# Overlapping the hand-over of token tile 0 with the end of the PLE phase: order of the ScalarE and VectorE work between the gate, the residual add and the x-transpose splits

A Trainium2 kernel in raw Bass, reviewed for correctness before it was run.

## The reference

~~~python
import math
import jax, jax.numpy as jnp
from jax import lax
import numpy as np
D_MODEL = 1024
BATCH = 1
SEQ = 256
DEPTH = 2
N_MIXERS = 2
D_PLE = 256
D_FF = 2816
GLA_HEADS = 4
GLA_DK = D_MODEL // 2 // GLA_HEADS
GLA_DV = D_MODEL // GLA_HEADS
GLA_KEY = GLA_HEADS * GLA_DK
GLA_VAL = GLA_HEADS * GLA_DV
GLA_GATE_RANK = 16
GLA_TAU = 16.0
GLA_CHUNK = 64
GLA_IN = 2 * GLA_KEY + 2 * GLA_VAL + GLA_GATE_RANK
LRU_WIDTH = (D_MODEL * 3) // 2
LRU_BLOCKS = 6
LRU_BLOCK_DIM = LRU_WIDTH // LRU_BLOCKS
LRU_CONV = 4
LRU_C = 8.0
DN_ALPHA = (2.0 * DEPTH) ** 0.25
DN_BETA = (8.0 * DEPTH) ** -0.25
LN_EPS = 1e-5
N_GLA = (DEPTH + 1) // 2
N_LRU = DEPTH // 2
kernel_name = "hybrid_gla_rglru_macaron_deepnorm"
def layer_norm(x, g, b):
    xf = x.astype(jnp.float32)
    mu = jnp.mean(xf, axis=-1, keepdims=True)
    var = jnp.mean(jnp.square(xf - mu), axis=-1, keepdims=True)
    return ((xf - mu) * lax.rsqrt(var + LN_EPS) * g + b).astype(x.dtype)
def swiglu(x, w_in, w_out):
    g, u = jnp.split(x @ w_in, 2, axis=-1)
    return (jax.nn.silu(g) * u) @ w_out
def gla_mixer(x, w_in, w_gate_up, b_gate, norm_g, w_out):
    B, S, _ = x.shape
    C = GLA_CHUNK
    nC = S // C
    proj = x @ w_in
    q, k, v, r, z = jnp.split(
        proj, [GLA_KEY, 2 * GLA_KEY, 2 * GLA_KEY + GLA_VAL, 2 * GLA_KEY + 2 * GLA_VAL], axis=-1)
    log_g = jax.nn.log_sigmoid((z @ w_gate_up + b_gate).astype(jnp.float32)) / GLA_TAU
    def heads(t, d):
        return t.astype(jnp.float32).reshape(B, nC, C, GLA_HEADS, d).transpose(1, 0, 3, 2, 4)
    qc = heads(q, GLA_DK) * (GLA_DK ** -0.5)
    kc = heads(k, GLA_DK)
    vc = heads(v, GLA_DV)
    gc = heads(log_g, GLA_DK)
    causal = jnp.tril(jnp.ones((C, C), dtype=bool))[:, :, None]
    def step(state, inp):
        q_, k_, v_, g_ = inp
        bcum = jnp.cumsum(g_, axis=2)
        o_inter = jnp.einsum('bhtk,bhkv->bhtv', q_ * jnp.exp(bcum), state)
        diff = bcum[:, :, :, None, :] - bcum[:, :, None, :, :]
        decay = jnp.exp(jnp.where(causal, diff, -jnp.inf))
        scores = jnp.einsum('bhtk,bhsk,bhtsk->bhts', q_, k_, decay)
        o = o_inter + jnp.einsum('bhts,bhsv->bhtv', scores, v_)
        b_last = bcum[:, :, -1:, :]
        new_state = (jnp.exp(b_last[:, :, 0, :])[..., None] * state
                     + jnp.einsum('bhsk,bhsv->bhkv', k_ * jnp.exp(b_last - bcum), v_))
        return new_state, o
    state0 = jnp.zeros((B, GLA_HEADS, GLA_DK, GLA_DV), jnp.float32)
    _, o = lax.scan(step, state0, (qc, kc, vc, gc))
    o = o.transpose(1, 0, 3, 2, 4).reshape(B, S, GLA_HEADS, GLA_DV)
    o = o * lax.rsqrt(jnp.mean(jnp.square(o), axis=-1, keepdims=True) + LN_EPS) * norm_g
    o = o.reshape(B, S, GLA_VAL) * jax.nn.silu(r.astype(jnp.float32))
    return (o.astype(x.dtype) @ w_out).astype(x.dtype)
def _lin_comb(c1, c2):
    a1, b1 = c1
    a2, b2 = c2
    return a1 * a2, a2 * b1 + b2
def rglru_mixer(x, w_in, conv_w, conv_b, w_a, b_a, w_i, b_i, lam, w_out):
    B, S, _ = x.shape
    xb, yb = jnp.split(x @ w_in, 2, axis=-1)
    xpad = jnp.pad(xb, ((0, 0), (LRU_CONV - 1, 0), (0, 0)))
    xc = conv_b + sum(xpad[:, j:j + S, :] * conv_w[j] for j in range(LRU_CONV))
    xh = xc.reshape(B, S, LRU_BLOCKS, LRU_BLOCK_DIM)
    r_gate = jax.nn.sigmoid((jnp.einsum('bsnd,nde->bsne', xh, w_a) + b_a).astype(jnp.float32))
    i_gate = jax.nn.sigmoid((jnp.einsum('bsnd,nde->bsne', xh, w_i) + b_i).astype(jnp.float32))
    r_gate = r_gate.reshape(B, S, LRU_WIDTH)
    i_gate = i_gate.reshape(B, S, LRU_WIDTH)
    log_a = -LRU_C * r_gate * jax.nn.softplus(-lam.astype(jnp.float32))
    a = jnp.exp(log_a)
    mult = jnp.sqrt(jnp.maximum(-jnp.expm1(2.0 * log_a), 0.0))
    bx = mult * (i_gate * xc.astype(jnp.float32))
    _, h = lax.associative_scan(_lin_comb, (a, bx), axis=1)
    y = h * jax.nn.gelu(yb.astype(jnp.float32))
    return (y.astype(x.dtype) @ w_out).astype(x.dtype)
def setup_inputs(seed: int = 0) -> dict:
    key = jax.random.key(seed)
    ks = jax.random.split(key, 24)
    f32 = jnp.float32
    def nrm(k, shape, scale):
        return jax.random.normal(k, shape, f32) * scale
    a0 = jax.random.uniform(ks[19], (N_LRU, LRU_WIDTH), f32, 0.9, 0.999) ** (1.0 / LRU_C)
    lru_lambda = jnp.log(a0) - jnp.log1p(-a0)
    return {
        "x": nrm(ks[0], (BATCH, SEQ, D_MODEL), 1.0),
        "p": nrm(ks[1], (DEPTH, BATCH, SEQ, D_PLE), 1.0),
        "ln_g": 1.0 + nrm(ks[2], (DEPTH, 3, D_MODEL), 0.02),
        "ln_b": nrm(ks[3], (DEPTH, 3, D_MODEL), 0.02),
        "ffn_w_in": nrm(ks[4], (DEPTH, 2, D_MODEL, 2 * D_FF), D_MODEL ** -0.5),
        "ffn_w_out": nrm(ks[5], (DEPTH, 2, D_FF, D_MODEL), DN_BETA * D_FF ** -0.5),
        "gla_w_in": nrm(ks[6], (N_GLA, D_MODEL, GLA_IN), D_MODEL ** -0.5),
        "gla_w_gate_up": nrm(ks[7], (N_GLA, GLA_GATE_RANK, GLA_KEY), GLA_GATE_RANK ** -0.5),
        "gla_b_gate": nrm(ks[8], (N_GLA, GLA_KEY), 0.1),
        "gla_norm_g": 1.0 + nrm(ks[9], (N_GLA, GLA_DV), 0.02),
        "gla_w_out": nrm(ks[10], (N_GLA, GLA_VAL, D_MODEL), DN_BETA * GLA_VAL ** -0.5),
        "lru_w_in": nrm(ks[11], (N_LRU, D_MODEL, 2 * LRU_WIDTH), D_MODEL ** -0.5),
        "lru_conv_w": nrm(ks[12], (N_LRU, LRU_CONV, LRU_WIDTH), LRU_CONV ** -0.5),
        "lru_conv_b": nrm(ks[13], (N_LRU, LRU_WIDTH), 0.02),
        "lru_w_a": nrm(ks[14], (N_LRU, LRU_BLOCKS, LRU_BLOCK_DIM, LRU_BLOCK_DIM), LRU_BLOCK_DIM ** -0.5),
        "lru_b_a": nrm(ks[15], (N_LRU, LRU_BLOCKS, LRU_BLOCK_DIM), 0.02),
        "lru_w_i": nrm(ks[16], (N_LRU, LRU_BLOCKS, LRU_BLOCK_DIM, LRU_BLOCK_DIM), LRU_BLOCK_DIM ** -0.5),
        "lru_b_i": nrm(ks[17], (N_LRU, LRU_BLOCKS, LRU_BLOCK_DIM), 0.02),
        "lru_lambda": lru_lambda,
        "lru_w_out": nrm(ks[18], (N_LRU, LRU_WIDTH, D_MODEL), DN_BETA * LRU_WIDTH ** -0.5),
        "ple_w_gate": nrm(ks[20], (DEPTH, D_MODEL, D_MODEL), D_MODEL ** -0.5),
        "ple_b_gate": nrm(ks[21], (DEPTH, D_MODEL), 0.02),
        "ple_w_proj": nrm(ks[22], (DEPTH, D_PLE, D_MODEL), DN_BETA * D_PLE ** -0.5),
    }
def reference(x, p, ln_g, ln_b, ffn_w_in, ffn_w_out, gla_w_in, gla_w_gate_up, gla_b_gate,
              gla_norm_g, gla_w_out, lru_w_in, lru_conv_w, lru_conv_b, lru_w_a, lru_b_a,
              lru_w_i, lru_b_i, lru_lambda, lru_w_out, ple_w_gate, ple_b_gate, ple_w_proj):
    for i in range(DEPTH):
        x = layer_norm(DN_ALPHA * x + 0.5 * swiglu(x, ffn_w_in[i, 0], ffn_w_out[i, 0]),
                       ln_g[i, 0], ln_b[i, 0])
        j = i // N_MIXERS
        if i % N_MIXERS == 0:
            mix = gla_mixer(x, gla_w_in[j], gla_w_gate_up[j], gla_b_gate[j],
                            gla_norm_g[j], gla_w_out[j])
        else:
            mix = rglru_mixer(x, lru_w_in[j], lru_conv_w[j], lru_conv_b[j], lru_w_a[j],
                              lru_b_a[j], lru_w_i[j], lru_b_i[j], lru_lambda[j], lru_w_out[j])
        x = layer_norm(DN_ALPHA * x + mix, ln_g[i, 1], ln_b[i, 1])
        x = layer_norm(DN_ALPHA * x + 0.5 * swiglu(x, ffn_w_in[i, 1], ffn_w_out[i, 1]),
                       ln_g[i, 2], ln_b[i, 2])
        gate = jax.nn.sigmoid(x @ ple_w_gate[i] + ple_b_gate[i])
        x = x + gate * (p[i] @ ple_w_proj[i])
    return x
_drawn_inputs = setup_inputs
def setup_inputs(seed=0):
    import zlib
    import numpy as np
    out = dict(_drawn_inputs(seed))
    spreads = {}
    factors = {'gla_w_gate_up': 2.98,
     'gla_b_gate': 7.034,
     'gla_norm_g': 26.401,
     'lru_conv_b': 3.261,
     'lru_b_a': 64.0,
     'lru_b_i': 56.319,
     'ple_b_gate': 8.0}
    for name, (base, spread) in spreads.items():
        noise = np.random.default_rng([zlib.crc32(name.encode()), seed]).standard_normal(out[name].shape)
        drawn = base * np.exp(spread * noise) if base else spread * noise
        out[name] = __import__('jax').numpy.asarray(drawn.astype(out[name].dtype))
    for name, factor in factors.items():
        out[name] = (out[name] * factor).astype(out[name].dtype)
    return out
~~~

## The kernel before

This version passed the check below.

Parts that the change does not touch are left out, as marked.

~~~python
from contextlib import ExitStack
import numpy as np
import concourse.bass as bass
from concourse import mybir
F32 = mybir.dt.float32
F32R = mybir.dt.float32r
U8 = mybir.dt.uint8
ALU = mybir.AluOpType
ACT = mybir.ActivationFunctionType
P = 128
T = 256
TT = T // P
D = 1024
KD = D // P
HALF = 512
HT = HALF // P
F = 2816
KF = F // P
CHUNKS = F // (HALF // 2)
DP = 256
HEADS = 4
DV = 256
LC = 64
LEVELS = 6
LRU_GROUPS = 3
LT = 4 * LRU_GROUPS
CONV = 4
UNITS = 4
RING = 4
CONV_STEPS = (CONV - 1) * HT
ALPHA = 4.0 ** 0.25
EPS = 1e-5
TAU = 16.0
LRU_C = 8.0
FFN_IN = 2 * CHUNKS
FFN_OUT = 2 * KF // UNITS
FFN = FFN_IN + FFN_OUT
GLA_OUT = 2 * KD // UNITS
GLA = 1 + 12 + GLA_OUT
LRU_OUT = 2 * LT // UNITS
LRU = 5 * LRU_GROUPS + LRU_OUT
CONV_AT = [0, 4, 9]
GELU_AT = [2, 7, 12]
GATES_AT = [6, 11, 14]
PLE = 5
SIZES = [FFN, GLA, FFN, PLE, FFN, LRU, FFN, PLE]
BASES = [sum(SIZES[:i]) for i in range(len(SIZES))]
PIECES = sum(SIZES)
C_BGATE = 0
C_NORMG = C_BGATE + HEADS
C_CONVW = C_NORMG + DV
C_CONVB = C_CONVW + LT * CONV
C_BA = C_CONVB + LT
C_BI = C_BA + LT
C_LAM = C_BI + LT
C_IDENT = C_LAM + LT
C_ALL = C_IDENT + P
def build(nc, stream, x_rows_d, xT_d, pT_d, row_params_d, params_d, masks_d, out, phases=8):
    ctx = ExitStack()
    with ctx:
        arena_at = nc.sbuf_base
        arena_at += -arena_at % 32
        KB = 1024
        ctx.enter_context(nc.sbuf_tensor("arena", [P, 196 * KB // 4], F32))
        def at(name, kb, shape, dt=F32):
            return nc.alloc_sbuf_tensor_at(name, [P] + shape, dt, offset=arena_at + kb * KB)
        def sb(name, shape, dt=F32):
            return ctx.enter_context(nc.sbuf_tensor(name, [P] + shape, dt))
        def sem(name):
            return ctx.enter_context(nc.semaphore(name))
# ... lines 71 to 123 left out
        ps = ctx.enter_context(nc.psum_tensor("ps", [P, 8, HALF], F32))
# ... lines 125 to 156 left out
        KINDS = ["ffn", "gla", "ffn", "ple", "ffn", "lru", "ffn", "ple"][:phases]
        n_pieces = BASES[phases] if phases < len(SIZES) else PIECES
        FFN_OF = {0: 0, 2: 1, 4: 2, 6: 3}
        LN_OF = {0: 0, 1: 1, 2: 2, 4: 3, 5: 4, 6: 5}
        PLE_OF = {3: 0, 7: 1}
        FIRST_OF = {2: 0, 4: 1, 5: 2, 6: 3}
        def f32(ap):
            return ap.bitcast(F32)
        def tok(t):
            return slice(t * P, (t + 1) * P)
        def half(h):
# ... lines 168 to 175 left out
        def _(sp):
# ... lines 177 to 196 left out
            for t in range(TT):
                sp.wait_ge(x_half_ready, 4 * (phases - 1) + 2 * (t + 1))
                sp.dma_start(out[tok(t), :], x_rows[:, t]).then_inc(out_landed, 16)
            sp.wait_ge(out_landed, 16 * TT)
        @block.tensor
        def _(pe):
# ... lines 203 to 218 left out
            def row_unit(slot, u, bank, k, t, x_hi, x_lo, first, last):
# ... lines 220 to 223 left out
                return pe.matmul(o, xl, w_hi[:, slot, u, :], start=False, stop=last)
            def feature_chunk(n, bank, x_hi=xT_hi, x_lo=xT_lo):
                for j in range(2):
                    piece_ready(n + j)
                    mm = feature_units((n + j) % RING, UNITS * j, range(UNITS), bank, x_hi, x_lo, j == 0, j == 1)
                    mm.then_inc(piece_used, 1)
            def turn_x(i, t, h):
                pe.wait_ge(x_half_ready, 4 * i + 2 * t + h + 1)
                for j in range(HT):
                    mm = pe.transpose(ps[:, 2 * t + h, tok(j)],
                                      x_rows[:, t, h * HALF + j * P:h * HALF + (j + 1) * P], ident)
                mm.then_inc(xT_psum, 1)
            def turn_o(t):
                pe.wait_ge(o_ready, HEADS * (t + 1))
# ... lines 238 to 242 left out
            def first_tiles(i, n, bank, tile_0_done):
                for t in range(TT):
                    if t == 0:
                        turn_x(i - 1, 0, 1)
                    for j in range(2):
                        x_ready(i, t, j)
                        piece_ready(n + j)
                        for u in range(UNITS):
                            if t == 0 and j == 1 and u == 3:
                                turn_x(i - 1, 1, 0)
                            mm = row_unit((n + j) % RING, u, bank + t, UNITS * j + u, t, xT_hi, xT_lo,
                                          j == 0 and u == 0, j == 1 and u == UNITS - 1)
                        if t == 1:
# ... lines 256 to 260 left out
            def first_chunk(i, n):
                if i == 0:
                    for j in range(2):
                        pe.wait_ge(xT_lo_ready, 2 * (j + 1))
                        for u in range(UNITS):
                            if j == 0 and u < UNITS - 1:
                                pe.wait_ge(first_lo, u + 1)
                            else:
                                piece_ready(n + j)
                            mm = feature_units(j, UNITS * j + u, [u], 0, xT_hi, xT_lo, j == 0, j == 1)
                        mm.then_inc(piece_used, 1)
                    return
                first_tiles(i, n, 4, first_psum)
                for t in range(TT):
                    pe.wait_ge(first_copied, 2 * FIRST_OF[i] + t + 1)
                    for m in range(HT):
                        mm = pe.transpose(ps[:, m // 2, (m % 2) * T + t * P:(m % 2) * T + (t + 1) * P],
                                          first_rows[:, t, m * P:(m + 1) * P], ident)
                mm.then_inc(first_turned, 1)
            def out_proj(i, n0, K, wait_k):
                units = 2 * K
                late = units - 2 * UNITS
                if K == KD:
                    for t in range(TT):
                        turn_o(t)
                        for q in range(late):
                            n = n0 + q // UNITS
                            if q % HT == 0:
                                piece_ready(n)
                                pe.wait_ge(oT_lo, 2 * t + q // HT + 1)
                            mm = row_unit(n % RING, q % UNITS, 4 + t, q, t, hT_hi, hT_lo, q == 0, q == K - 1)
                            if t == 1 and q % UNITS == UNITS - 1:
                                mm.then_inc(piece_used, 1)
                for q in range(late if K != KD else 0):
# ... lines 295 to 302 left out
                    if q % UNITS == UNITS - 1:
                        mm.then_inc(piece_used, 1)
                    elif q == K - 1 and K != LT:
                        mm.then_inc(half_done, 1)
                for t in range(TT):
                    for q in range(late, units):
# ... lines 309 to 316 left out
                        if t == 1 and q % UNITS == UNITS - 1:
                            mm.then_inc(piece_used, 1)
                        elif t == 0 and (q == units - 1 or K == LT and q % UNITS == UNITS - 1):
                            mm.then_inc(tile_done, 1)
            def ffn(i):
                f, n = FFN_OF[i], BASES[i]
                first_chunk(i, n)
                with pe.Fori(0, (CHUNKS - 1) // 2) as it:
                    for j in range(2):
                        pe.wait_ge(hidden_ready, 2 * it + (CHUNKS * f + j))
                        for jj in range(2):
                            m = 2 + 2 * j + jj
                            pe.wait_ge(lo_ready, 4 * it + (n + m + 1))
                            mm = feature_units((n + m) % RING, UNITS * jj, range(UNITS), 2 * ((1 + j) % 2), xT_hi,
                                               xT_lo, jj == 0, jj == 1)
                            mm.then_inc(piece_used, 1)
# ... lines 333 to 338 left out
            def ple(i):
# ... lines 340 to 348 left out
                for t in range(TT):
                    for j in range(2):
                        piece_ready(n + 3 + j)
                        for u in range(UNITS):
                            if t == 1 and j == 1 and u == 2 and i + 1 < len(KINDS):
                                turn_x(i, 0, 0)
                            mm = row_unit((n + 3 + j) % RING, u, 2 * t, UNITS * j + u, t, xT_hi, xT_lo,
                                          j == 0 and u == 0, j == 1 and u == UNITS - 1)
                        if t == 1:
# ... lines 358 to 360 left out
            def gla(i):
# ... lines 362 to 375 left out
                for k in range(KD):
                    o = ps[:, 4, 0:T]
                    wh, wl = (w[:, slot, k // HT, (k % HT) * P:(k % HT + 1) * P] for w in (w_hi, w_lo))
                    pe.matmul(o, wh, xT_hi[:, k], start=k == 0, stop=False)
                    pe.matmul(o, wh, xT_lo[:, k], start=False, stop=False)
                    mm = pe.matmul(o, wl, xT_hi[:, k], start=False, stop=k == KD - 1)
                mm.then_inc(z_psum, 1)
                for j in range(2):
                    piece_ready(n + 3 + j)
                    mm = feature_units((n + 3 + j) % RING, UNITS * j, range(UNITS), 2, xT_hi, xT_lo, j == 0, j == 1)
                    if j == 0:
                        gate_logits()
                mm.then_inc(piece_used, 1)
                feature_chunk(n + 5, 0)
                def rows_piece(m, bank):
                    j = (m - 7) % 2
                    piece_ready(n + m)
                    for u in range(UNITS):
                        for t in range(TT):
                            mm = row_unit((n + m) % RING, u, bank + t, UNITS * j + u, t, xT_hi, xT_lo,
                                          j == 0 and u == 0, j == 1 and u == UNITS - 1)
                    mm.then_inc(piece_used, 1)
# ... lines 398 to 476 left out
                                    wh, wl = (w[:, slot, 2 * b + gate, k * T + mt * P:k * T + (mt + 1) * P]
                                              for w in (w_hi, w_lo))
                                    pe.matmul(o, wh, xc_hi[:, 2 * b + k], start=k == 0 and mt == 0, stop=False,
                                              skip_group_check=True)
                                    pe.matmul(o, wh, xc_lo[:, 2 * b + k], start=False, stop=False,
                                              skip_group_check=True)
                                    mm = pe.matmul(o, wl, xc_hi[:, 2 * b + k], start=False, stop=k == 1,
                                                   skip_group_check=True)
                    mm.then_inc(piece_used, 1)
                first_chunk(i, n + CONV_AT[0])
                for g in range(LRU_GROUPS):
                    if g:
                        pe.wait_ge(gelu_ready, g)
                    feature_chunk(n + GELU_AT[g], 2)
                    if g + 1 < LRU_GROUPS:
                        pe.wait_ge(conv_ready, CONV_STEPS * (g + 1))
                        feature_chunk(n + CONV_AT[g + 1], 0)
                    gates(g)
                def wait_k(k):
                    if k == 0:
                        pe.wait_ge(i_ready, LT)
                    if k % 4 == 0:
                        pe.wait_ge(y_lo, k // 4 + 1)
                out_proj(i, n + 5 * LRU_GROUPS, LT, wait_k)
            pe.wait_ge(params_landed, 16)
            for i, kind in enumerate(KINDS):
                {"ffn": ffn, "gla": gla, "lru": lru, "ple": ple}[kind](i)
        @block.scalar
        def _(act):
            issued = [1]
            links = [0]
            def split_one(slot, landed, free):
                act.wait_ge(raw_landed[slot], landed)
                if free is not None:
                    act.wait_ge(piece_used, free)
                act.activation(w_hi[:, slot], raw[:, slot], ACT.Copy).then_inc(hi_ready, 1)
            def split_to(m):
                while issued[0] <= min(m, n_pieces - 1):
                    n = issued[0]
                    split_one(n % RING, 16 * (n // RING + (n % RING > 0)), n - RING + 1 if n >= RING else None)
                    issued[0] += 1
            def chain(ins):
                links[0] += 1
                ins.then_inc(act_chain, 1)
                act.wait_ge(act_chain, links[0])
            def x_parts(i):
                if i + 1 < len(KINDS):
                    for t in range(TT):
                        for h in range(2):
                            act.wait_ge(xT_psum, 4 * i + 2 * t + h + 1)
                            act.activation(xT_hi[:, HT * h:HT * (h + 1), tok(t)],
                                           ps[:, 2 * t + h, :].rearrange("p (j n) -> p j n", n=P), ACT.Copy
                                           ).then_inc(xT_hi_ready, 1)
            def out_split(i, n0, K):
                last = n0 + 2 * K // UNITS - 1
                split_to(last + 3)
                x_parts(i)
            def first_copy(i, n, between):
                if i:
                    act.wait_ge(first_psum, FIRST_OF[i] + 1)
                    act.activation(first_rows[:, 0], ps[:, 4, :], ACT.Copy).then_inc(first_copied, 1)
                    between()
                    act.wait_ge(piece_used, n + 2)
                    act.activation(first_rows[:, 1], ps[:, 5, :], ACT.Copy).then_inc(first_copied, 1)
            def ffn(i):
                f, n = FFN_OF[i], BASES[i]
                def chunk(par, before, after, c, silu_free):
                    before()
                    if i and silu_free is None:
                        act.wait_ge(first_turned, FIRST_OF[i] + 1)
                    else:
                        act.wait_ge(piece_used, 2 * c + (n + 2))
                    if silu_free is not None:
                        act.wait_ge(hidden_ready, silu_free)
                    act.activation(silu_t[:, par], ps[:, 2 * par, :], ACT.Silu).then_inc(silu_done, 1)
                    after()
                    act.wait_ge(hidden_ready, c + (CHUNKS * f + 1))
                    act.activation(hT_hi[:, bass.ds(2 * c, 2), :],
                                   hid_t[:, par].rearrange("p (k t) -> p k t", t=T), ACT.Copy).then_inc(hidden_hi, 1)
                split_to(n + 2)
                first_copy(i, n, lambda: split_to(n + 3))
                if f:
                    load_p(f)
                chunk(0, lambda: split_to(n + 3), lambda: split_to(n + 4), 0, None)
                with act.Fori(0, (CHUNKS - 1) // 2) as it:
                    for j in range(2):
                        def split(m):
                            split_one((n + m) % RING, 16 * it + 16 * ((n + m) // RING + ((n + m) % RING > 0)), 4 * it + (n + m - 3))
                        chunk((1 + j) % 2, lambda: split(5 + 2 * j), lambda: split(6 + 2 * j), 2 * it + (1 + j),
                              2 * it + (CHUNKS * f + j))
                issued[0] += 4 * ((CHUNKS - 1) // 2)
                out_split(i, n + FFN_IN, KF)
            def load_p(f):
                if f in (1, 3):
                    act.wait_ge(pT_landed, 16 * (f // 2 + 1))
                    if f == 3:
                        act.wait_ge(piece_used, BASES[3] + 3)
                    act.activation(pT_hi[:], pT[:], ACT.Copy).then_inc(pT_hi_ready, 1)
            def ple(i):
                l, n = PLE_OF[i], BASES[i]
                split_to(n + 3)
                for c in range(2):
                    for t in range(TT):
                        act.wait_ge(gate_ready, 4 * l + 2 * c + t + 1)
                        act.activation(ple_gate[:, c, t], ple_gate[:, c, t], ACT.Sigmoid).then_inc(sig_ready, 1)
                        if c == 0:
                            split_to(n + 4 + 2 * t)
                x_parts(i)
            def gla(i):
                n, ln = BASES[i], LN_OF[i]
                S = lambda m: split_to(n + m)
                def v_copy(c, bank):
                    act.wait_ge(piece_used, n + 2 + 7 * c)
                    act.activation(v_rows[:, :, half(c)], ps[:, bank:bank + 2, :], ACT.Copy).then_inc(v_copied, 1)
                S(3)
                v_copy(0, 6)
                S(4)
                act.wait_ge(z_psum, 1)
                act.activation(zT_hi[:], ps[:, 4, 0:T], ACT.Copy).then_inc(z_hi, 1)
                S(5)
                S(6)
                act.wait_ge(piece_used, n + 4)
                for h in range(HEADS):
                    act.activation(dec[0][:, h * T:(h + 1) * T], ps[:, 5 + h // 2, (h % 2) * T:(h % 2 + 1) * T], ACT.Abs,
                                   bias=small_in[:, C_BGATE + h:C_BGATE + h + 1]).then_inc(abs_done, 1)
                act.wait_ge(abs_done, HEADS)
                chain(act.activation(dec[0][:], dec[0][:], ACT.Exp, scale=-1.0))
                act.activation(dec[0][:], dec[0][:], ACT.Ln, bias=1.0).then_inc(softplus_ready, 1)
                S(7)
                act.wait_ge(piece_used, n + 5)
                act.activation(qT[:], ps[:, 2:4, :].rearrange("p a b -> p (a b)"), ACT.Copy,
                               scale=float(P) ** -0.5).then_inc(q_copied, 1)
                S(8)
                S(9)
                act.wait_ge(piece_used, n + 7)
                act.activation(kT[:], ps[:, 0:2, :].rearrange("p a b -> p (a b)"), ACT.Copy).then_inc(k_copied, 1)
                S(10)
                def decay_of(l):
                    act.wait_ge(d_ready, 2 * (l + 1))
                    act.activation(dec[l % 2][:], dec[l % 2][:], ACT.Exp, scale=1.0 / TAU).then_inc(e_ready, 1)
                def r_gate(c):
                    act.wait_ge(piece_used, n + 11 + 2 * c)
                    act.activation(r_rows[:, :, half(c)], ps[:, 2 * c:2 * c + 2, :], ACT.Silu).then_inc(r_silu, 1)
                decay_of(0)
                decay_of(1)
                S(11)
                v_copy(1, 2)
                decay_of(2)
                S(12)
                decay_of(3)
                S(13)
                decay_of(4)
                S(14)
# ... lines 630 to 640 left out
                act.activation(khat_rows[:].rearrange("p a b -> p (a b)"), ps[:, 0:2, :].rearrange("p a b -> p (a b)"),
                               ACT.Copy).then_inc(khat_copied, 1)
                act.wait_ge(kv_psum, 1)
                act.activation(state[0][:].rearrange("p a b -> p (a b)"), ps[:, 2:4, :].rearrange("p a b -> p (a b)"),
                               ACT.Copy).then_inc(state_ready, 1)
                for t, bank in ((0, 6), (1, 2)):
                    act.wait_ge(o_psum, t + 1)
# ... lines 648 to 652 left out
                for t, bank in ((0, 4), (1, 0)):
                    for h in range(2):
                        act.wait_ge(oT_psum, 2 * t + h + 1)
                        act.activation(hT_hi[:, HT * h:HT * (h + 1), tok(t)],
                                       ps[:, bank + h, :].rearrange("p (j n) -> p j n", n=P), ACT.Copy).then_inc(oT_hi, 1)
                out_split(i, n + 13, KD)
            def lru(i):
                n, ln = BASES[i], LN_OF[i]
                S = lambda m: split_to(n + m)
# ... lines 662 to 674 left out
                def xc_high(g):
                    act.wait_ge(conv_ready, CONV_STEPS * (g + 1))
                    if g:
                        act.wait_ge(piece_used, n + GATES_AT[g - 1] + 1)
                    act.activation(xc_hi[:], xc_T[g % 2][:], ACT.Copy).then_inc(xc_hi_ready, 1)
                def gelu(g):
                    act.wait_ge(piece_used, n + GELU_AT[g] + 2)
# ... lines 682 to 701 left out
                def y_high(g):
                    act.wait_ge(y_ready, g + 1)
                    act.activation(hT_hi[:, 4 * g:4 * (g + 1)], i_T[g % 2][:], ACT.Copy).then_inc(y_hi, 1)
                S(2)
                first_copy(i, n, lambda: S(3))
# ... lines 707 to 740 left out
            act.wait_ge(xT_landed, 16)
            act.activation(xT_hi[:, 0:HT], xT_in[:, 0:HT], ACT.Copy).then_inc(xT_hi_ready, 2)
            for u in range(UNITS):
                act.wait_ge(unit_landed[u], 16)
                act.activation(w_hi[:, 0, u], raw[:, 0, u], ACT.Copy
                               ).then_inc(first_hi if u < UNITS - 1 else hi_ready, 1)
            act.wait_ge(xT_second_landed, 16)
            act.activation(xT_hi[:, HT:], xT_in[:, HT:], ACT.Copy).then_inc(xT_hi_ready, 2)
            split_to(2)
            act.wait_ge(params_landed, 16)
# ... lines 751 to 755 left out
        def _(dve):
# ... lines 757 to 769 left out
            def add_residual(t, h, coef):
                chain(dve.scalar_tensor_tensor(out=u_rows[:, t, half(h)], in0=ps[:, 4 + 2 * h + t, :], scalar=coef,
                                               in1=x_rows[:, t, half(h)], op0=ALU.mult, op1=ALU.add))
                chain(dve.bn_stats(stats[:, t, h], u_rows[:, t, half(h)]))
            def x_low(i, t):
                for h in range(2 if i + 1 < len(KINDS) else 0):
                    dve.wait_ge(xT_hi_ready, 4 * (i + 1) + 2 * t + h + 1)
                    dst = (slice(None), slice(HT * h, HT * (h + 1)), tok(t))
                    dve.tensor_tensor(xT_lo[dst], ps[:, 2 * t + h, :].rearrange("p (j n) -> p j n", n=P),
                                      f32(xT_hi[dst]), ALU.subtract).then_inc(xT_lo_ready, 1)
            def out_norm(i, n0, K, coef):
                ln = LN_OF[i]
                last = n0 + 2 * K // UNITS - 1
                split_to(n0 + (K - 1) // UNITS + 3)
                if K == LT:
                    pass
                elif K % UNITS:
                    dve.wait_ge(half_done, ln // 3 * 2 + (ln % 3) // 2 + 1)
                else:
# ... lines 789 to 794 left out
                for t in range(TT):
# ... lines 796 to 808 left out
                    for h in range(2):
# ... lines 810 to 814 left out
                        dve.scalar_tensor_tensor(out=x_rows[:, t, half(h)], in0=u_rows[:, t, half(h)],
                                                 scalar=rstd[:, t, 1:2], in1=row_params[:, 1, half(h)],
                                                 op0=ALU.mult, op1=ALU.add).then_inc(x_half_ready, 1)
                    if t == 0:
                        x_low(i, 0)
                x_low(i, 1)
                split_to(last + 3)
            def ffn(i):
# ... lines 823 to 829 left out
                                      ).then_inc(hidden_ready, 1)
                    after()
                    dve.wait_ge(hidden_hi, c + (CHUNKS * f + 1))
                    dst = hT_lo[:, bass.ds(2 * c, 2), :]
                    dve.tensor_tensor(dst, hid_t[:, par].rearrange("p (k t) -> p k t", t=T),
                                      f32(hT_hi[:, bass.ds(2 * c, 2), :]), ALU.subtract).then_inc(hidden_lo, 1)
                split_to(n + 2)
                if f in (1, 3):
                    dve.wait_ge(pT_hi_ready, f // 2 + 1)
                    dve.tensor_tensor(pT_lo[:], pT[:], f32(pT_hi[:]), ALU.subtract).then_inc(pT_lo_ready, 1)
                chunk(0, lambda: split_to(n + 3), lambda: split_to(n + 4), 0, None)
                with dve.Fori(0, (CHUNKS - 1) // 2) as it:
                    for j in range(2):
                        def split(m):
                            split_one((n + m) % RING, 4 * it + (n + m + 1))
                        chunk((1 + j) % 2, lambda: split(5 + 2 * j), lambda: split(6 + 2 * j), 2 * it + (1 + j),
                              2 * it + (CHUNKS * f + j))
                issued[0] += 4 * ((CHUNKS - 1) // 2)
                if i == 0:
                    dve.wait_ge(x_landed, 16)
                out_norm(i, n + FFN_IN, KF, 0.5 / ALPHA)
            def ple(i):
                l, n = PLE_OF[i], BASES[i]
                split_to(n + 3)
                dve.wait_ge(row_params_landed, 16 * (i + 1))
                def biased(c, t):
                    if t == 0:
                        dve.wait_ge(gate_tile_done, 2 * l + c + 1)
                    else:
                        dve.wait_ge(piece_used, n + 2 + 3 * c)
                    dve.tensor_tensor(ple_gate[:, c, t], ps[:, 2 * t if c else 4 + t, :], row_params[:, 0, half(c)], ALU.add
                                      ).then_inc(gate_ready, 1)
                def add(c, t):
                    dve.wait_ge(sig_ready, 4 * l + 2 * c + t + 1)
                    chain(dve.tensor_tensor(ple_gate[:, c, t], ple_gate[:, c, t], ps[:, 2 * t + 1 if c else 6 + t, :], ALU.mult))
                    return dve.tensor_tensor(x_rows[:, t, half(c)], x_rows[:, t, half(c)], ple_gate[:, c, t], ALU.add)
                biased(0, 0)
                split_to(n + 4)
                biased(0, 1)
                dve.wait_ge(piece_used, n + 3)
                chain(add(0, 0))
                chain(add(0, 1))
                split_to(n + 5)
                biased(1, 0)
                add(1, 0).then_inc(x_half_ready, 2)
                split_to(n + 6)
                biased(1, 1)
                add(1, 1).then_inc(x_half_ready, 2)
                x_low(i, 0)
                x_low(i, 1)
            def gla(i):
                n, ln = BASES[i], LN_OF[i]
                S = lambda m: split_to(n + m)
                S(4)
                dve.wait_ge(z_hi, 1)
                dve.tensor_tensor(zT_lo[:], ps[:, 4, 0:T], f32(zT_hi[:]), ALU.subtract).then_inc(z_lo, 1)
                S(6)
                dve.wait_ge(abs_done, HEADS)
                for h in range(HEADS):
                    last = dve.tensor_scalar(dec[1][:, h * T:(h + 1) * T], ps[:, 5 + h // 2, (h % 2) * T:(h % 2 + 1) * T],
                                             small_in[:, C_BGATE + h:C_BGATE + h + 1], 0.0, ALU.add, ALU.min)
                    if h < HEADS - 1:
                        last.then_inc(dve_chain, 1)
                links[0] += HEADS - 1
                chain(last)
                S(7)
                dve.wait_ge(softplus_ready, 1)
                chain(dve.tensor_tensor(dec[1][:], dec[1][:], dec[0][:], ALU.subtract))
                dve.wait_ge(reset_set, 2)
                dve.tensor_tensor_scan(bcum[:], qk[0][:], dec[1][:], 0.0, ALU.mult, ALU.add).then_inc(b_ready, 1)
                S(9)
                def operands(l):
                    size = LC >> l
                    dve.wait_ge(e_ready, l + 1)
                    if l == 0:
                        dve.wait_ge(q_copied, 1)
                        dve.wait_ge(k_copied, 1)
                        dve.wait_ge(b_ready, 1)
                    if l >= 2:
                        dve.wait_ge(s_psum, l - 1)
                    for src, part in ((kT, slice(0, size // 2)), (qT, slice(size // 2, size))):
                        blocks = [a[:].rearrange("p (b s) -> p b s", s=size)[:, :, part] for a in (qk[l % 2], dec[l % 2], src)]
                        dve.tensor_tensor(*blocks, ALU.mult).then_inc(qk_ready, 1)
                def take(l):
                    dve.wait_ge(s_psum, l + 1)
                    bank = 4 + 2 * (l % 2)
                    dve.copy_predicated(scores[:], mask[:, l:l + 1, :].to_broadcast([P, 2 * HEADS, P]),
                                        ps[:, bank:bank + 2, :].rearrange("p a (b n) -> p (a b) n", n=P)
                                        ).then_inc(s_taken, 1)
                    dve.wait_ge(s_taken, l + 1)
                operands(0)
                S(10)
                for l in range(LEVELS + 1):
                    if l + 1 < LEVELS:
# ... lines 924 to 942 left out
                for c in (1, 2):
                    bank = 4 * (c - 1)
                    dve.wait_ge(kv_psum, c + 1)
                    for h in range(HEADS):
                        dve.scalar_tensor_tensor(out=state[c][:, h], in0=state[c - 1][:, h],
                                                 scalar=decay[:, h * 4 + c:h * 4 + c + 1],
                                                 in1=ps[:, bank + h // 2, (h % 2) * DV:(h % 2 + 1) * DV],
                                                 op0=ALU.mult, op1=ALU.add).then_inc(state_ready, 1)
                    if c == 1:
                        dve.wait_ge(state_ready, 1 + HEADS)
                dve.wait_ge(r_scaled, 1)
                for t, bank in ((0, 6), (1, 2)):
# ... lines 955 to 960 left out
                    for h in range(2):
                        dve.wait_ge(oT_hi, 2 * t + h + 1)
                        dst = (slice(None), slice(HT * h, HT * (h + 1)), tok(t))
                        dve.tensor_tensor(hT_lo[dst], ps[:, 4 - 4 * t + h, :].rearrange("p (j n) -> p j n", n=P),
                                          f32(hT_hi[dst]), ALU.subtract).then_inc(oT_lo, 1)
                out_norm(i, n + 13, KD, 1.0 / ALPHA)
            def lru(i):
                n, ln = BASES[i], LN_OF[i]
                S = lambda m: split_to(n + m)
                def taps(g):
                    dve.wait_ge(conv_init, 4 * (g + 1))
                    xc = xc_T[g % 2]
                    for back in range(1, CONV):
                        for j in range(4):
                            w = C_CONVW + (4 * g + j) * CONV + CONV - 1 - back
                            dve.scalar_tensor_tensor(out=xc[:, j, back:], in0=ps[:, j // 2, (j % 2) * T:(j % 2 + 1) * T - back],
                                                     scalar=small_in[:, w:w + 1], in1=xc[:, j, back:],
                                                     op0=ALU.mult, op1=ALU.add).then_inc(conv_ready, 1)
                        if back < CONV - 1:
                            dve.wait_ge(conv_ready, CONV_STEPS * g + HT * back)
                def xc_low(g):
                    dve.wait_ge(xc_hi_ready, g + 1)
# ... lines 983 to 990 left out
                def keep(g):
                    dve.wait_ge(th_ready, g + 1)
                    dve.wait_ge(a2_ready, g + 1)
                    chain(dve.scalar_tensor_tensor(out=m_T[:], in0=r_T[g % 2][:], scalar=1.0, in1=m_T[:],
                                                   op0=ALU.add, op1=ALU.mult))
                    dve.tensor_scalar(m_T[:], m_T[:], 0.0, None, ALU.max).then_inc(m2_ready, 1)
                def recurrence(g):
# ... lines 998 to 1001 left out
                    for j in range(4):
                        dve.tensor_tensor_scan(r_T[g % 2][:, j], a_T[:, j], i_T[g % 2][:, j], 0.0, ALU.mult, ALU.add).then_inc(h_ready, 1)
                    dve.wait_ge(h_ready, 4 * (g + 1))
                    dve.wait_ge(gelu_ready, g + 1)
# ... lines 1006 to 1036 left out
                out_norm(i, n + 5 * LRU_GROUPS, LT, 1.0 / ALPHA)
            dve.wait_ge(xT_hi_ready, 2)
            dve.tensor_tensor(xT_lo[:, 0:HT], xT_in[:, 0:HT], f32(xT_hi[:, 0:HT]), ALU.subtract).then_inc(xT_lo_ready, 2)
            for u in range(UNITS):
                if u < UNITS - 1:
# ... lines 1042 to 1044 left out
                dve.tensor_tensor(w_lo[:, 0, u], raw[:, 0, u], f32(w_hi[:, 0, u]), ALU.subtract
                                  ).then_inc(first_lo if u < UNITS - 1 else lo_ready, 1)
            dve.wait_ge(xT_hi_ready, 4)
            dve.tensor_tensor(xT_lo[:, HT:], xT_in[:, HT:], f32(xT_hi[:, HT:]), ALU.subtract).then_inc(xT_lo_ready, 2)
            split_to(3)
            u, s, s2, poly, neg = (small[:, j] for j in range(5))
            dve.wait_ge(lam_exp, 1)
            chain(dve.tensor_scalar(s, u, 2.0, None, ALU.add))
            chain(dve.reciprocal(s, s))
            chain(dve.tensor_tensor(s, s, u, ALU.mult))
            chain(dve.tensor_tensor(s2, s, s, ALU.mult))
            chain(dve.tensor_scalar(poly, s2, 1.0 / 19, 1.0 / 17, ALU.mult, ALU.add))
            for odd in range(15, 0, -2):
                chain(dve.tensor_tensor(poly, poly, s2, ALU.mult))
                chain(dve.tensor_scalar(poly, poly, 1.0 / odd, None, ALU.add))
            chain(dve.tensor_tensor(poly, poly, s, ALU.mult))
            chain(dve.tensor_scalar(neg, small_in[:, C_LAM:C_LAM + LT], -1.0, 0.0, ALU.mult, ALU.max))
            chain(dve.scalar_tensor_tensor(out=poly, in0=poly, scalar=2.0, in1=neg, op0=ALU.mult, op1=ALU.add))
            dve.tensor_scalar(lru_c[:], poly, -LRU_C, None, ALU.mult).then_inc(c_ready, 1)
            dve.wait_ge(masks_landed, 16)
# ... lines 1065 to 1068 left out
        def _(pool):
# ... lines 1070 to 1074 left out
            def load_rows(i):
                if i < len(KINDS):
                    if i:
                        pool.wait_ge(x_half_ready, 4 * i)
                    pool.dma_start(row_params[:].rearrange("p a b -> p (a b)"), row_params_d[i].partition_broadcast(P)
                                   ).then_inc(row_params_landed, 16)
            def inverse_root(dst, src, scale, eps):
                width = dst.shape[-1]
                chain(pool.tensor_scalar(dst, src, scale, eps, ALU.mult, ALU.add))
                return pool.tensor_tensor(dst, dst, expo[:, 0:width], ALU.pow)
            def norm(i):
# ... lines 1086 to 1216 left out
def kernel(**inputs):
# ... lines 1218 to 1221 left out
    args = [nc.dram_tensor(k, v.shape, mybir.dt.from_np(v.dtype), kind="ExternalInput").ap() for k, v in arrays.items()]
    out = nc.dram_tensor("out", [T, D], F32, kind="ExternalOutput").ap()
# ... lines 1224 to 1227 left out
~~~

## The change

The PLE phase finishes token tile 0 before tile 1, so tile 0 of the new x can be transposed and split into high and low parts while tile 1's gate is still being processed. The change replaces `x_parts` with a per-tile `x_high(i, t)`. ScalarE calls it for tile 0 right after the tile-0 sigmoid of the second half. VectorE moves `x_low(i, 0)` ahead of `add(1, 1)` and pushes the weight split `split_to(n + 6)` behind that add, so the next phase's first matmuls can start sooner.

~~~diff
--- before.py
+++ after.py
@@ -518,20 +518,20 @@
             def chain(ins):
                 links[0] += 1
                 ins.then_inc(act_chain, 1)
                 act.wait_ge(act_chain, links[0])
-            def x_parts(i):
+            def x_high(i, t):
                 if i + 1 < len(KINDS):
-                    for t in range(TT):
-                        for h in range(2):
-                            act.wait_ge(xT_psum, 4 * i + 2 * t + h + 1)
-                            act.activation(xT_hi[:, HT * h:HT * (h + 1), tok(t)],
-                                           ps[:, 2 * t + h, :].rearrange("p (j n) -> p j n", n=P), ACT.Copy
-                                           ).then_inc(xT_hi_ready, 1)
+                    for h in range(2):
+                        act.wait_ge(xT_psum, 4 * i + 2 * t + h + 1)
+                        act.activation(xT_hi[:, HT * h:HT * (h + 1), tok(t)],
+                                       ps[:, 2 * t + h, :].rearrange("p (j n) -> p j n", n=P), ACT.Copy
+                                       ).then_inc(xT_hi_ready, 1)
             def out_split(i, n0, K):
                 last = n0 + 2 * K // UNITS - 1
                 split_to(last + 3)
-                x_parts(i)
+                x_high(i, 0)
+                x_high(i, 1)
             def first_copy(i, n, between):
                 if i:
                     act.wait_ge(first_psum, FIRST_OF[i] + 1)
                     act.activation(first_rows[:, 0], ps[:, 4, :], ACT.Copy).then_inc(first_copied, 1)
@@ -580,9 +580,11 @@
                         act.wait_ge(gate_ready, 4 * l + 2 * c + t + 1)
                         act.activation(ple_gate[:, c, t], ple_gate[:, c, t], ACT.Sigmoid).then_inc(sig_ready, 1)
                         if c == 0:
                             split_to(n + 4 + 2 * t)
-                x_parts(i)
+                        elif t == 0:
+                            x_high(i, 0)
+                x_high(i, 1)
             def gla(i):
                 n, ln = BASES[i], LN_OF[i]
                 S = lambda m: split_to(n + m)
                 def v_copy(c, bank):
@@ -871,12 +873,12 @@
                 chain(add(0, 1))
                 split_to(n + 5)
                 biased(1, 0)
                 add(1, 0).then_inc(x_half_ready, 2)
+                biased(1, 1)
+                x_low(i, 0)
+                add(1, 1).then_inc(x_half_ready, 2)
                 split_to(n + 6)
-                biased(1, 1)
-                add(1, 1).then_inc(x_half_ready, 2)
-                x_low(i, 0)
                 x_low(i, 1)
             def gla(i):
                 n, ln = BASES[i], LN_OF[i]
                 S = lambda m: split_to(n + m)
~~~

## The check

The check is the build for the chip, then a run in the instruction-level simulator with its race detector on. The run must end, and the outputs must be finite and agree with the reference within bounds. The ways it can end:

A. it passes
B. a data race: two accesses to the same memory (SBUF, PSUM or DRAM) that nothing orders, a PSUM bank conflict among them
C. a semaphore race: a wait that different increments can meet, or an increment or clear that is not ordered with a wait and can change what the wait sees
D. deadlock or hang: instructions wait on each other for ever, whether the build finds the cycle, the simulator stops, or the run times out
E. NaN or inf turns up in an output or on the way
F. wrong values: finite, but they differ from the reference by more than the check allows
G. a read of memory that was never written or still holds another tile's data, or an access out of bounds
H. the build refuses the kernel: no space, an operand or instruction that the hardware rules do not allow, or a check of the builder such as low-precision accumulation
I. the chip stops the program with an error

## The review, before the run

**Deadlock (the main risk, since three in-order queues were reordered against each other).** Only the PLE at `i = 3` has a successor, the FFN at phase 4.

- ScalarE, after sigmoid (1,0), waits for `xT_psum` 13 and 14.
- 13 comes from `turn_x(i, 0, 0)` inside PE's last gate piece. It needs `x_half_ready` >= 13, which `add(1, 0).then_inc(x_half_ready, 2)` meets. That add needs only sigmoid (1,0), already issued.
- 14 comes from `turn_x(i - 1, 0, 1)`, the first act of `first_tiles`, ahead of any `x_ready` or `piece_ready`. It needs `x_half_ready` >= 14, met by the same add.
- VectorE `biased(1, 1)` waits for `piece_used` n+5. PE reaches that with pieces n+3 and n+4, whose low parts come from earlier splits.
- `x_low(i, 0)` waits for `xT_hi_ready` 17 and 18, from `x_high(i, 0)`, which does not need sigmoid (1,1).
- `add(1, 1)` waits for sigmoid (1,1). ScalarE runs it after `x_high(i, 0)`, and its `gate_ready` came from `biased(1, 1)`, which VectorE issued before blocking in `x_low`.

`split_to(n + 6)` is the place that deserves the least trust. Piece n+6 is the FFN's second piece, and PE needs its low part at `piece_ready(n + j)`, j = 1. That is before `turn_x(i - 1, 1, 0)` at u = 3, which feeds `x_high(i, 1)` and then `x_low(i, 1)`. Placing the split after `x_low(i, 1)` would close a cycle. It stands before, and what now precedes it (`add(1, 1)`) needs nothing from PE beyond `turn_x(i, 0, 1)`. ScalarE's high part of n+6 is issued in the c = 0 loop by `split_to(n + 4 + 2 * t)`, needing `piece_used` n+3. The late low split can at most delay the refill of n+10, which nobody needs before then.

**xT_hi and xT_lo reused.** ScalarE now writes `xT_hi[:, 0:4, tok(0)]` while PE may still run tile 1.
- Tile-0 readers finish before the `gate_tile_done` increment behind `biased(1, 0)`, then `gate_ready`, then sigmoid (1,0), all ahead of the write. `turn_x` also follows them in PE order.
- The remaining PE reads are k = 6, 7 of `tok(1)`, disjoint from k = 0..3 of `tok(0)`.
- The h = 1 half waits for a transpose issued after the whole PLE.
- VectorE's `xT_lo` writes still follow `biased(1, 1)` and so `piece_used` n+5.

**PSUM banks.**
- Bank 0: `biased(1, 0)` reads it before `add(1, 0)`, and `turn_x(i, 0, 0)` writes after.
- Bank 1: `add(1, 0)` reads it before its increment, and `turn_x(i, 0, 1)` writes after.
- Banks 2 and 3: `biased(1, 1)` and `add(1, 1)` read them; their transposes need `x_half_ready` 15 and 16, both met only after `add(1, 1)`.
- The early FFN row units write bank 4, last read by `biased(0, 0)`.
- `x_high` on bank 1 beside `x_low` on bank 0, or PE on bank 2 beside ScalarE on bank 0, are different banks.

**Counts.** Each PLE still adds 4 to `sig_ready`, `gate_ready` and `x_half_ready`; the one with a successor also adds 4 each to `xT_hi_ready` and `xT_lo_ready`. All are in the old order, so no threshold moves. `x_low` has no `chain`, so `links` stays right.

**Other buffers.**
- `row_params` reloads at `x_half_ready` >= 16, after `biased(1, 1)` has read it.
- `first_rows` is written after `x_high(i, 1)`, hence after `add(1, 1)` is done with `ple_gate`, even if the arena aliases them.
- PE reads `x_rows[:, 0]` while `add(1, 1)` writes `x_rows[:, 1]`; these are disjoint.

**Last phase.** At `i = 7` both helpers do nothing and `split_to` is capped by `n_pieces - 1`; the output waits are unchanged.

**out_split.** It calls `x_high(i, 0)` then `x_high(i, 1)`, the same instructions as before. A leftover `x_parts` call in an unshown part is a small build risk.

**Numerics.** Every operation and operand is unchanged.

Chances: A 93%, B 2.5%, C 0.5%, D 2%, E 0.3%, F 0.7%, G 0.3%, H 0.5%, I 0.2%.

Forecast: A

## The result

The version passed the check.

## Which parts matter

Each of these was run through the same check:

- the change without its part at lines 875 to 878 (from `split_to(n + 6)`) of the kernel before: passed the check

## Why

**The whole change passed. It also passed without the VectorE reorder at lines 875 to 878 of the kernel before.** That second run puts ScalarE's early `x_high(i, 0)` with the old VectorE order. So the ScalarE move passes without the VectorE move. The VectorE part alone, with the old `x_parts`, was not run.

**No cycle across the three queues, at `i = 3`.**
- ScalarE now runs sigmoid (1,0), `x_high(i, 0)`, sigmoid (1,1), `x_high(i, 1)`. The early call waits for `xT_psum` 13 and 14.
- On PE, `turn_x(i, 0, 0)` is in the last gate piece, and `turn_x(i - 1, 0, 1)` opens the next phase's `first_tiles`. They need `x_half_ready` 13 and 14.
- `add(1, 0).then_inc(x_half_ready, 2)` raises the count from 12 to 14. The one wait on another engine inside that add is for sigmoid (1,0), which ScalarE issues before the early call.
- VectorE issues `biased(1, 1)` before `x_low(i, 0)`, so sigmoid (1,1) has its `gate_ready`. `add(1, 1)` then waits for that sigmoid, which needs nothing from VectorE after `biased(1, 1)`.

**Slips that would close a cycle (read from the code, not run).**
- `x_high(i, 1)` moved before sigmoid (1,1). ScalarE would wait there for `xT_psum` 15, which needs `x_half_ready` 15 from `add(1, 1)`. That add waits for sigmoid (1,1), which ScalarE issues after `x_high(i, 1)`.
- `x_low(i, 0)` moved before `biased(1, 1)` with the old `x_parts` kept. VectorE would wait for `xT_hi_ready` 17 from `x_parts`, which ScalarE issues after sigmoid (1,1). That sigmoid waits for `biased(1, 1)`, behind `x_low(i, 0)` on VectorE.
- `split_to(n + 6)` moved after `x_low(i, 1)`. PE takes piece n+6 at `piece_ready(n + j)` with j = 1, before `turn_x(i - 1, 1, 0)` at u = 3. `x_low(i, 1)` needs that transpose, while PE would need the low part behind it. This takes `piece_ready`, whose body is left out, to wait for that low part.

**xT_hi overwritten while PE still reads it.** After `turn_x(i, 0, 0)`, PE has k = 6 and 7 of tile 1 left. ScalarE's h = 0 write covers k = 0 to 3 of `tok(0)`, so the two are disjoint. All tile-0 reads stand before that transpose in PE's order, and ScalarE waits for its `xT_psum`. The Trainium skill, "TensorE: Matmul & The Clock Gate", states that matmuls complete in program order. The h = 1 half waits for a transpose issued after the whole PLE.

**PSUM banks.** `biased(1, 0)` reads bank 0 and `add(1, 0)` reads bank 1, both before the increments that admit the tile-0 transposes. Banks 2 and 3 are read by `biased(1, 1)` and `add(1, 1)`. The tile-1 transposes into them need counts 15 and 16, which only `add(1, 1)` gives. Had `split_to(n + 6)` stood ahead of `add(1, 1)` as `x_low(i, 0)` does, incrementing `x_half_ready` to 16 before that add's multiply had read bank 3 would have let PE overwrite the bank under it.

**Counts.** The same increments occur in the same order on each semaphore, so every threshold is met by the same increment as before. What an increment implies about other VectorE work did change: the tile-0 `xT_lo_ready` increments no longer come after `add(1, 1)`. `x_low` contains no `chain`, so `links` is unaffected.

**Not settled.** The bodies of `piece_ready`, `x_ready` and VectorE's `split_to` are left out above. No timing is shown, so the gain in overlap is not established.

## On a chip

The pass says nothing about how much time the earlier hand-over saves on a chip. Three engines may be in PSUM at once around the tile-0 transposes; the Trainium skill, "PSUM — Partial Sum Buffer", says that two engines on one bank and quadrant at the same time raise an error and can corrupt data. By the code's semaphores the banks in use at one time differ, but no chip run is shown.

## The review in hindsight

The forecast was right. The deciding step was tracing ScalarE's new wait back to `add(1, 0)` and finding "That add needs only sigmoid (1,0), already issued", together with the observation that VectorE issues `biased(1, 1)` before it blocks in `x_low`. Those two lines, with the place of the two tile-0 transposes in PE's order, rule out a cycle through sigmoid (1,1).

The review put least trust in the placement of `split_to(n + 6)`, named the move that would deadlock, and checked that the chosen place stands before `x_low(i, 1)`. The run without the VectorE reorder, which keeps that split in its old place, passed too, so both placements passed in the simulator.

One weak spot is the remark that the late split delays only the refill of n+10, "which nobody needs before then". It is asserted without a count of when that piece is needed. The code bears out the part about n+10: PE takes n+6 before n+10, and ScalarE splits n+10 in the FFN's loop, after `x_high(i, 1)`. But the late split can also hold PE at piece n+6, so "at most" is too strong; that is a delay and not a cycle.

## What to carry to other kernels

When work is moved earlier in one in-order queue, trace its wait back through every other queue to the instruction that satisfies it. Confirm that none of those producers stands behind the moved wait. When a tile's hand-over is pulled into the tail of a phase, list which slices and PSUM banks the tail still reads or writes and match them against the early accesses. If increments keep their number and order per semaphore, each old threshold is still met by the same increment. Check again what each wait was relied on to imply about other work in the producer's queue, since the reorder can change that.
